# A change to a kernel

A Trainium2 kernel in Tile for eight cores. Each change is traced through the code before it is run; then its result is given, and at the end why.

## The inputs

From the reference program:

~~~python
D_MODEL = 1024
BATCH = 1
SEQ = 512
DEPTH = 1
N_HEADS = 16
HEAD_DIM = 64
N_KV = 4
HPG = N_HEADS // N_KV
ATTN_DIM = N_HEADS * HEAD_DIM
KV_DIM = N_KV * HEAD_DIM
CMP_BLOCK = 32
CMP_STRIDE = 16
CMP_HIDDEN = 256
SEL_BLOCK = 64
N_SEL = 16
WINDOW = 512
Q_BLOCK = 128
FORCE_BONUS = 1e4
LRU_WIDTH = 1024
LRU_BLOCKS = 16
LRU_BW = LRU_WIDTH // LRU_BLOCKS
CONV_W = 4
LRU_C = 8.0
D_FF = -(-8 * D_MODEL // 768) * 256
IN_DIM = ATTN_DIM + 6 * KV_DIM + 3 * N_HEADS + 2 * LRU_WIDTH + 2 * D_MODEL
EPS = 1e-6
kernel_name = "hybrid_nsa_rglru_gated_block"
~~~

The reference program's inputs, by name, type and shape, before any split over the cores:

~~~text
x: bfloat16 [1, 512, 1024]
norm1_g: bfloat16 [1, 1024]
w_in: bfloat16 [1, 1024, 6704]
q_norm_g: bfloat16 [1, 64]
k_norm_g: bfloat16 [1, 3, 64]
cmp_pos_k: bfloat16 [1, 32, 64]
cmp_w1_k: bfloat16 [1, 32, 64, 256]
cmp_b1_k: bfloat16 [1, 256]
cmp_w2_k: bfloat16 [1, 256, 64]
cmp_b2_k: bfloat16 [1, 64]
cmp_pos_v: bfloat16 [1, 32, 64]
cmp_w1_v: bfloat16 [1, 32, 64, 256]
cmp_b1_v: bfloat16 [1, 256]
cmp_w2_v: bfloat16 [1, 256, 64]
cmp_b2_v: bfloat16 [1, 64]
conv_w: bfloat16 [1, 4, 1, 1024]
conv_b: bfloat16 [1, 1024]
lru_wa: bfloat16 [1, 16, 64, 64]
lru_ba: bfloat16 [1, 1024]
lru_wi: bfloat16 [1, 16, 64, 64]
lru_bi: bfloat16 [1, 1024]
lru_lambda: bfloat16 [1, 1024]
w_o_attn: bfloat16 [1, 1024, 1024]
w_o_lru: bfloat16 [1, 1024, 1024]
w_out: bfloat16 [1, 1024, 1024]
norm2_g: bfloat16 [1, 1024]
w_gate: bfloat16 [1, 1024, 2816]
w_up: bfloat16 [1, 1024, 2816]
w_down: bfloat16 [1, 2816, 1024]
~~~

## The kernel

This version passes the check below. Parts that the changes do not touch are left out, as marked.

~~~python
import numpy as np
import ml_dtypes
import concourse.bass as bass
from concourse import mybir
C8 = ("core_a", "core_b", "hbm")
A = mybir.ActivationFunctionType
ALU = mybir.AluOpType
BF = mybir.dt.bfloat16
F16 = mybir.dt.float16
F32 = mybir.dt.float32
EPS = 1e-6
NH = 2
TH = 512 // NH
QT = TH // 128
def input_shard_spec():
    return {
        "conv_w": (None, None, None, C8),
        "conv_b": (None, C8),
        "lru_wa": (None, C8, None, None),
        "lru_ba": (None, C8),
        "lru_wi": (None, C8, None, None),
        "lru_bi": (None, C8),
        "lru_lambda": (None, C8),
        "w_o_attn": (None, None, C8),
        "w_o_lru": (None, None, C8),
        "w_out": (None, None, C8),
# ... lines 27 to 33 stand in the diff
    ident = np.eye(128, dtype=np.float32)
    bones = np.zeros((128, 128), np.float32)
    bones[:64, :64] = 1.0 / 64
    bones[64:, 64:] = 1.0 / 64
    cend = np.arange(31) * 16 + 31
    cb = np.concatenate([ident, bones], 1).astype(ml_dtypes.bfloat16)
    kk = np.arange(-384, 128)
    krel = np.where(kk[None, :] <= p[:, None], kk[None, :], -1e32).astype(np.float32)
    tq = np.arange(4)[None, :, None] * 128 + p[:, None, None]
    crel = np.where(cend[None, None, :] <= tq, cend[None, None, :], -1e32).astype(np.float32)
    tt = np.zeros((128, 32), np.float32)
    tt[:31, :31] = np.eye(31)
    tt[31, :31] = 1.0
    cf = np.concatenate([krel, crel.reshape(128, 124), tt], 1).astype(np.float32)
    sl = np.power(2.0, -8.0 * np.arange(1, 17) / 16).astype(np.float32)
    per = np.zeros((8, 128, 2), np.float32)
# ... lines 50 to 55 stand in the diff
        self.sems = list(cc.sems)
    def __call__(self, ev, src, pattern, how="repeat"):
        s = self.sems.pop(0)
        n = self.cc.remote_dma_broadcast_einops(ev, src, remote_sem=s, **{how: pattern})
        self.cc.wait_inc(s, n, acquire=[ev])
def kernel(tc, ins, outs):
    nc = tc.nc
    cb_np, cf_np, per_np = _tables()
# ... lines 64 to 66 left out
    V, S, P, T, D = nc.vector, nc.scalar, nc.gpsimd, nc.tensor, nc.sync
    with tc.sbuf_pool(name="w", bufs=1) as wp, tc.sbuf_pool(name="t", bufs=2) as tp, \
            tc.psum_pool(name="ps", bufs=1) as pp:
        def W(shape, dt, name):
            return wp.tile(shape, dt, name=name)
        ev_l = W([128, 8, 512], BF, "ev_l")
        ev = {"l": ev_l}
        for h in range(NH):
# ... lines 75 to 82 stand in the diff
def _body(tc, ins, outs, W, tp, pp, ev, xchg, cb_d, cf_d, per_d):
    nc = tc.nc
    V, S, P, T, D = nc.vector, nc.scalar, nc.gpsimd, nc.tensor, nc.sync
    def tmp(shape, dt, name, bufs=2, tag=None):
        return tp.tile(shape, dt, name=name, tag=tag or name, bufs=bufs)
    def k1(shape, dt, name):
        return tmp(shape, dt, name, 10, "k1")
    def big(shape, dt, name):
        return tmp(shape, dt, name, 3, "big")
    def wt(name):
        return tmp([128, 8, 128], BF, name, 7, "wt")
    def mm(shape=(128, 512), dt=F32):
        return pp.tile(list(shape), dt, name="mm", tag="mm", bufs=6)
    def after(inst, other):
        tc.add_manual_dep(inst.ins, other.ins.name, mybir.DependencyInfo(
            mybir.DependencyClass.Sync, mybir.DependencyReason.DATA), reason="group activation tables")
    pid = D.partition_id()
    grp = pid // 2
    def small(name, shape, src, dt=BF):
        t = W(shape, dt, name)
        D.dma_start(out=t[:], in_=src)
        return t
    def col1(src):
        return src.rearrange("(p o) -> p o", o=1)
    def wcols(name, c0):
        t = wt(name)
        D.dma_start(out=t[:], in_=win[:, :, bass.ds(pid * 128 + c0, 128)])
        return t
# ... lines 111 to 114 left out
        D.dma_start(out=t[:], in_=src)
# ... lines 116 to 119 left out
    D.dma_start(out=x_sb[:, 0], in_=xin[:, 0])
    cb = W([128, 256], BF, "cb")
    D.dma_start(out=cb[:], in_=cb_d[:])
    ident, bones = cb[:, 0:128], cb[:, 128:256]
    for i in range(1, 4):
        D.dma_start(out=x_sb[:, i], in_=xin[:, i])
    g1 = small("g1", [128, 8], ins["norm1_g"][0].rearrange("(k p) -> p k", p=128))
    wq = wcols("wq", 0)
    gq = W([128, 1], BF, "gq")
    for h in range(2):
        D.dma_start(out=gq[64 * h:64 * h + 64], in_=col1(ins["q_norm_g"][0]))
    gk = small("gk", [128, 1], ins["k_norm_g"][0, 1:3].rearrange("a (p o) -> (a p) o", o=1))
    wkk = wt("wkk")
    kvpair(wkk, 2, 4)
    lam = small("lam", [128, 1], col1(ins["lru_lambda"][0]))
    wl = wcols("wl", 2608)
    cw = small("cw", [128, 4], ins["conv_w"][0, :, 0, :].rearrange("i p -> p i"))
# ... lines 137 to 158 stand in the diff
        for h in range(2 if n == "k" else 1):
            D.dma_start(out=w2[n][:, :, 64 * h:64 * h + 64],
                        in_=ins["cmp_w2_" + n][0].rearrange("(h p) d -> p h d", p=128))
    wm = [wcols("wm0", 4656)]
    wm.append(wcols("wm1", 5680))
    wol = wload(wt("wol"), ins["w_o_lru"][0].rearrange("(k p) n -> p k n", p=128))
    gc = W([128, 1], BF, "gc")
    b2k = W([128, 1], BF, "b2k")
    for h in range(2):
        r = slice(64 * h, 64 * h + 64)
        D.dma_start(out=gc[r], in_=col1(ins["k_norm_g"][0, 0]))
        D.dma_start(out=b2k[r], in_=col1(ins["cmp_b2_k"][0]))
    b2v = small("b2v", [1, 64], ins["cmp_b2_v"][:, :])
    woa = wload(wt("woa"), ins["w_o_attn"][0].rearrange("(k p) n -> p k n", p=128))
    xo = small("xo", [128, 4, 128], xin[:, :, bass.ds(pid * 128, 128)])
    g2 = small("g2", [128, 1], col1(ins["norm2_g"][0]))
# ... lines 175 to 183 stand in the diff
    epst = W([128, 1], F32, "epst")
    V.memset(epst[:], EPS)
    ones = W([128, 128], BF, "ones")
    V.memset(ones[:], 1.0)
    onesf = W([128, 128], F32, "onesf")
    P.memset(onesf[:], 1.0)
    zw = W([128, 512], BF, "zw")
    V.memset(zw[:], 0.0)
    pw = mm()
    for _ in range(14):
        T.matmul(pw[:], zw[:, 0:128], zw[:], start=True, stop=True)
    S.preload_act_table_set("natural_log_exp_and_others")
    ssa = W([128, 4], F32, "ssa")
    ssb = W([128, 4], F32, "ssb")
    r1 = W([128, 4], F32, "r1")
    dgr = W([128, 4, 128], F16, "dgr")
    g1f = W([128, 8], F32, "g1f")
    for i in range(4):
        ja = tmp([128, 512], BF, "ja", 3, "sq")
        S.activation(ja[:], x_sb[:, i, 0:512], A.Square, accum_out=ssa[:, i:i + 1])
        jb = tmp([128, 512], BF, "jb", 3, "sq")
        V.tensor_tensor_reduce(out=jb[:], in0=x_sb[:, i, 512:1024], in1=x_sb[:, i, 512:1024], scale=1.0,
                               scalar=0.0, op0=ALU.mult, op1=ALU.add, accum_out=ssb[:, i:i + 1])
        ci = slice(i, i + 1)
        V.tensor_scalar(ssb[:, ci], ssb[:, ci], 1.0 / 1024, EPS, op0=ALU.mult, op1=ALU.add)
        S.activation(r1[:, ci], ssa[:, ci], A.Ln, scale=1.0 / 1024, bias=ssb[:, ci])
        S.activation(r1[:, ci], r1[:, ci], A.Exp, scale=-0.5)
        V.tensor_scalar(dgr[:, i], ident, r1[:, ci], None, op0=ALU.mult)
    P.tensor_copy(g1f[:], g1[:])
    for i2 in range(2):
        for k2 in range(4):
            pt = mm([128, 2, 256])
            for a in range(2):
                for i in range(2):
                    ti = 2 * i2 + i
# ... lines 219 to 221 left out
            ts = slice(256 * i2, 256 * i2 + 256)
            if k2 % 2 == 0:
                V.tensor_tensor(hT[:, 2 * k2:2 * k2 + 2, ts], pt[:],
                                g1[:, 2 * k2:2 * k2 + 2].rearrange("p (a o) -> p a o", o=1).broadcast_to([128, 2, 256]),
                                op=ALU.mult)
            else:
                for a in range(2):
                    k = 2 * k2 + a
                    S.activation(hT[:, k, ts], pt[:, a], A.Copy, scale=g1f[:, k:k + 1])
    def proj(w):
        p = mm()
        for k in range(8):
            last = T.matmul(p[:], w[:, k], hT[:, k], start=k == 0, stop=k == 7)
        return p
    gqs = W([128, 1], F32, "gqs")
# ... lines 237 to 242 stand in the diff
    for a, raw in enumerate((war, wir)):
        for b in range(2):
            r = slice(64 * b, 64 * b + 64)
            P.tensor_copy(wai[r, a, r], raw[r])
    dgc = W([128, 4, 128], BF, "dgc")
    for i in range(4):
        P.tensor_scalar(dgc[:, i], ident, cw[:, i:i + 1], None, op0=ALU.mult)
    kb2 = W([128, 2, 512], F32, "kb2")
    cb2 = W([128, 2, 4, 31], F32, "cb2")
    for h in range(2):
        P.tensor_scalar(kb2[:, h], krel, per[:, h:h + 1], None, op0=ALU.mult)
# ... lines 254 to 268 stand in the diff
        return rr
    def hn_scale(p, rr, gain, out, n=512):
        V.scalar_tensor_tensor(out, p[:, :n], gain, rr[:, :n], op0=ALU.mult, op1=ALU.mult)
    vt = W([128, 4, 128], BF, "vt")
    gts = W([128, 4, 6], F32, "gts")
    def values(i2):
        pv = mm([128, 2, 134])
        for i in range(2):
# ... lines 277 to 282 stand in the diff
    hu = W([128, 2, 2, 31], F32, "hu")
    hid = W([128, 2, 2, 31], BF, "hid")
    kb = [W([128, 16, 32], BF, "kb" + n) for n in "kv"]
# ... lines 286 to 292 stand in the diff
        eng(dst[:, :, 8:16], src[:, 16:512].rearrange("p (n j l) -> p l n j", j=8, l=2)[:, l])
    def positions():
# ... lines 295 to 300 stand in the diff
        ph = mm([32, 256])
# ... lines 302 to 310 stand in the diff
        for f in range(2):
            T.matmul(pht[:, f, 0:31], hs[:, 128 * f:128 * f + 128], tt[0:32, 0:31], start=True, stop=True)
        return pht
    def hidden_bias(a, pht):
        for f in range(2):
            V.tensor_scalar(hx[:, a, f], pht[:, f, 0:31], b1f[a][:, f:f + 1], None, op0=ALU.add)
    def gelu_in():
        V.tensor_tensor(hu[:], hx[:], hx[:], op=ALU.mult)
        V.tensor_scalar(hu[:], hu[:], 0.044715, 1.0, op0=ALU.mult, op1=ALU.add)
        V.tensor_tensor(hu[:], hu[:], hx[:], op=ALU.mult)
        V.tensor_scalar(hu[:], hu[:], -27.0, None, op0=ALU.max)
    def gelu_act():
        S.activation(hu[:], hu[:], A.Exp, scale=-1.5957691216057308)
        S.activation(hu[:], hu[:], A.Ln, bias=1.0)
        S.activation(hu[:], hu[:], A.Exp, scale=-1.0)
    def gelu_out():
        V.tensor_tensor(hid[:], hx[:], hu[:], op=ALU.mult)
# ... lines 328 to 345 stand in the diff
        def __init__(self, i, h):
            self.i, self.h, self.n = i, h, 128 * (i + 1)
            self.hf, u = divmod(i, QT)
            self.hr = slice(64 * h, 64 * h + 64)
            self.us = slice(128 * u, 128 * u + 128)
        def scores(self):
            i, n = self.i, self.n
            self.pS = [mm() for _ in range(2)]
            for b in range(2):
                T.matmul(self.pS[b][:, 0:n], qT[self.hr, 128 * i:128 * i + 128], kT[b][self.h][self.hr, 0:n],
# ... lines 356 to 370 stand in the diff
                             accum_out=self.sm[:, b:b + 1])
# ... lines 372 to 394 stand in the diff
                    js = slice(128 * j, 128 * j + 128)
                    T.matmul(po[self.hf][self.hr, self.us], vt[:, j, 64 * b:64 * b + 64], self.pt[b][:, js],
                             start=False, stop=False)
    sbc = W([128, 2, 4, 31], F32, "sbc")
    nmc = W([128, 2, 4], F32, "nmc")
    smc = W([128, 2, 4], F32, "smc")
    pbc = W([128, 2, 4, 31], BF, "pbc")
    ptc = W([32, 2, 512], BF, "ptc")
    def wide(t):
        return t[:].rearrange("p h (i o) -> p h i o", o=1).broadcast_to([128, 2, 4, 31])
    def cmp_scores():
        out = []
        for h in range(2):
            hr = slice(64 * h, 64 * h + 64)
            psc = mm([128, 4, 32])
            for i in range(4):
                T.matmul(psc[:, i, 0:31], qT[hr, 128 * i:128 * i + 128], kcT[hr, 0:31], start=True, stop=True)
            out.append(psc)
        return out
    def cmp_rowmax(pscs):
        for h in range(2):
            V.tensor_tensor(sbc[:, h], pscs[h][:, :, 0:31], cb2[:, h], op=ALU.add)
        V.tensor_reduce(nmc[:], sbc[:], axis=mybir.AxisListType.X, op=ALU.min)
        V.tensor_scalar(nmc[:], nmc[:], 1e20, None, op0=ALU.min)
        V.tensor_tensor(sbc[:], sbc[:], wide(nmc), op=ALU.subtract)
    def cmp_exp():
        S.activation(sbc[:], sbc[:], A.Exp, scale=-1.0)
    def cmp_weights():
        V.tensor_reduce(smc[:], sbc[:], axis=mybir.AxisListType.X, op=ALU.add)
        V.tensor_scalar(smc[:], smc[:], 1e-30, None, op0=ALU.max)
        V.reciprocal(smc[:], smc[:])
        for h in range(2):
            V.tensor_tensor(smc[:, h], smc[:, h], gts[:, :, 3 * h:3 * h + 1].rearrange("p i o -> p (i o)"),
                            op=ALU.mult)
        V.tensor_tensor(pbc[:], sbc[:], wide(smc), op=ALU.mult)
    def cmp_trans():
        pct = mm([32, 2, 512], BF)
# ... lines 432 to 443 stand in the diff
    S.activation(sp[:, 1:2], lam[:], A.Abs)
    S.activation(sp[:, 1:2], sp[:, 1:2], A.Exp, scale=-1.0)
    S.activation(sp[:, 1:2], sp[:, 1:2], A.Ln, bias=1.0)
# ... lines 447 to 601 stand in the diff
    xoT = W([128, 512], F32, "xoT")
    def own_x():
        pxo = mm([128, 512], BF)
        for i in range(4):
            T.transpose(pxo[:, 128 * i:128 * i + 128], xo[:, i], ident)
        V.tensor_copy(xoT[:], pxo[:])
    idf = W([128, 128], F32, "idf")
    P.tensor_copy(idf[:], ident)
    ml = [W([128, TH], F32, f"ml{h}") for h in range(NH)]
    def merge_l(hf):
        sl = slice(hf * TH, hf * TH + TH)
        pl = mm([128, TH])
        for k in range(8):
            T.matmul(pl[:], wol[:, k], ev["l"][:, k, sl], start=k == 0, stop=k == 7)
        V.scalar_tensor_tensor(ml[hf][:], mg[1][:, sl], 1.0, pl[:], op0=ALU.add, op1=ALU.mult)
    def merge_a(hf):
        sl = slice(hf * TH, hf * TH + TH)
        pa = mm([128, TH])
        for k in range(8):
            T.matmul(pa[:], woa[:, k], ev["a", hf][:, k], start=k == 0, stop=k == 7)
# ... lines 622 to 624 left out
        V.tensor_tensor(mb[:], ma[:], ml[hf][:], op=ALU.add)
        xchg(ev["m", hf][:], mb[:], "R p f -> S p R f")
    x2 = [W([128, TH], F32, f"x2_{h}") for h in range(NH)]
    mine_x = [W([128, TH // 2 + QT], F32, f"mine_x{h}") for h in range(NH)]
    def out_x(hf):
        sl = slice(hf * TH, hf * TH + TH)
        p = mm([128, TH])
        for k in range(8):
            T.matmul(p[:], wout[:, k], ev["m", hf][:, k], start=k == 0, stop=k == 7)
        V.scalar_tensor_tensor(x2[hf][:], p[:], 0.5, xoT[:, sl], op0=ALU.mult, op1=ALU.add)
        V.tensor_scalar(mine_x[hf][:, 0:TH // 2].bitcast(BF), x2[hf][:], g2[:], None, op0=ALU.mult)
        sq = tmp([128, TH], BF, "sqx")
        S.activation(sq[:], x2[hf][:], A.Square)
        pq = mm([128, QT])
        for u in range(QT):
            T.matmul(pq[:, u:u + 1], sq[:, 128 * u:128 * u + 128], ones[:, 0:1], start=True, stop=True)
# ... lines 641 to 654 stand in the diff
        pr = mm([128, TH])
        T.matmul(pr[:], onesf[:], dr[:].rearrange("p a b -> p (a b)"), start=True, stop=True)
# ... lines 657 to 708 stand in the diff
    merge_a(0)
# ... lines 710 to 718 stand in the diff
~~~

## The check

Each version is built for the chip and then run in the instruction-level simulator with its race detector on. The run must end, and the outputs must be finite and agree with the reference within bounds. A version can fail by a data race, a semaphore race, a deadlock, NaN or inf, wrong values, a read of memory that it has not written, or a refusal by the build. The simulator fills memory that was never written with NaN and refuses most reads of bytes that still belong to an earlier tile. Tile gives a tile its slot at its first write; tiles of one tag take their slots in the order in which the code first writes them, while other ready work may be reordered; a deadlock over slots is found when the kernel is built.

## Change 1, to the kernel above

~~~diff
--- before.py
+++ after.py
@@ -27,7 +27,7 @@
         "norm2_g": (None, C8),
         "w_gate": (None, None, C8),
         "w_up": (None, None, C8),
-        "w_down": (None, C8, None),
+        "w_down": (None, None, C8),
     }
 def _tables():
     p = np.arange(128)
@@ -50,6 +50,20 @@
     for c in range(8):
         per[c] = -sl[2 * c:2 * c + 2]
     return cb, cf, per
+ORDER = """
+    pq/PE pk/PE sqq/ACT rmq/PE sqk/ACT px/PE rrq/ACT qT/DVE rmk/PE xbp/DVE pos/PE rrk/ACT pc/PE posc/DVE T1/ACT
+    kk/DVE conv/PE bl10/DVE bl00/ACT bl01/DVE pg/PE xc/ACT ksw/DVE bl11/DVE pr0/PE gg/ACT sc3/PE sc7/PE th0/ACT
+    rw3/DVE pr1/PE z/ACT rw7/DVE val0/PE th1/ACT val1/PE vt0/DVE T2/ACT t1a/POOL sc1/PE vt1/DVE sc6/PE t1b/POOL
+    av/ACT rw1/DVE hid1/PE gte/ACT om1/ACT gtr/DVE ex1/ACT om2/DVE ex3/ACT hid0/PE we1/DVE hs1/DVE dgb1/POOL
+    om3/ACT we3/DVE dga1/POOL rw6/DVE dga3/POOL ex7/ACT t1c/POOL ht1/PE pm1/PE hs0/DVE hb1/DVE dgb3/DVE ex6/ACT
+    scan/DVE we7/DVE ht0/PE tr3/PE mgr1/ACT hb0/DVE dgb7/POOL tr1/PE we6/DVE open/PE ea1/ACT sc0/PE eb3/ACT
+    gin/DVE dgb6/POOL ea3/ACT eb1/ACT dga6/POOL va3/PE va1/PE lru_o/DVE tr6/PE gact/ACT dga7/DVE sc2/PE rw0/DVE
+    ea6/ACT gout/DVE tr7/PE rw2/DVE eb6/ACT pkc/PE ex0/ACT kcb/DVE va6/PE ea7/DVE pvc/PE csq/ACT sc4/PE eb7/ACT
+    vc/DVE we0/DVE crm/PE rw4/DVE crr/ACT dgb0/POOL va7/PE ex2/ACT dga0/POOL sc5/PE kcT/DVE tr0/PE rw5/DVE csc/PE
+    eb0/ACT ex4/ACT we2/DVE pm0/PE crow/DVE dgb2/POOL ex5/ACT dga2/POOL we4/DVE cexp/ACT we5/DVE dga4/POOL ea0/ACT
+    mgr0/ACT cw/DVE va0/PE dga5/POOL tr2/PE eb2/ACT dgb4/POOL T3/ACT dgb5/POOL tr4/PE ea2/DVE ctr/PE eb4/DVE
+    tr5/PE ptc1/ACT ptc0/DVE va2/PE ea5/DVE ea4/ACT ae0/PE eb5/ACT aT0/DVE va4/PE mg/ACT va5/PE ae1/PE aT1/DVE
+"""
 class _Exchange:
     def __init__(self, cc):
         self.cc = cc
@@ -75,8 +89,10 @@
             ev["a", h] = W([128, 8, TH], BF, f"ev_a{h}")
             ev["m", h] = W([128, 8, TH], BF, f"ev_m{h}")
             ev["x", h] = W([128, 8, TH // 2 + QT], F32, f"ev_x{h}")
-            ev["d", h] = W([128, 8, TH], BF, f"ev_d{h}")
-            ev["o", h] = W([128, QT, 8, 128], BF, f"ev_o{h}")
+            for f in range(3):
+                ev["g", h, f] = W([128, 8, TH], BF, f"ev_g{h}{f}")
+            for u in range(QT):
+                ev["o", h, u] = W([128, 8, 128], BF, f"ev_o{h}{u}")
         with tc.collective(replica_groups=[list(range(8))], shared_outs=[e[:] for e in ev.values()],
                            sems=len(ev)) as cc:
             _body(tc, ins, outs, W, tp, pp, ev, _Exchange(cc), cb_d, cf_d, per_d)
@@ -137,22 +153,24 @@
     cbias = small("cbias", [128, 1], col1(ins["conv_b"][0]))
     wkc = wt("wkc")
     kvpair(wkc, 0, 1)
+    pos = {}
+    for n in "kv":
+        pos[n] = small("pos" + n, [16, 128], ins["cmp_pos_" + n][0].rearrange("(j l) d -> j (l d)", l=2))
     war = small("war", [128, 64], ins["lru_wa"][0].rearrange("b k j -> (b k) j"))
     wir = small("wir", [128, 64], ins["lru_wi"][0].rearrange("b k j -> (b k) j"))
     ba = small("ba", [128, 1], col1(ins["lru_ba"][0]))
     bi = small("bi", [128, 1], col1(ins["lru_bi"][0]))
-    wg_l = wcols("wg_l", 3632)
     per = small("per", [128, 2], per_d[bass.ds(pid, 1)].rearrange("a p n -> (a p) n"), F32)
     cf = small("cf", [128, 668], cf_d[:], F32)
     krel, crel, tt = cf[:, 0:512], cf[:, 512:636], cf[:, 636:668]
+    wg_l = wcols("wg_l", 3632)
     wv = W([128, 8, 134], BF, "wv")
     kvpair(wv, 3, 5)
     D.dma_start(out=wv[:, :, 128:134], in_=win[:, :, bass.ds(pid * 6 + 2560, 6)])
-    pos, w1, w2, b1 = {}, {}, {}, {}
+    w1, w2, b1 = {}, {}, {}
     for n in "kv":
         w1[n] = big([128, 16, 256], BF, "w1" + n)
         D.dma_start(out=w1[n][:], in_=ins["cmp_w1_" + n][0].rearrange("(j l) d f -> (l d) j f", l=2))
-        pos[n] = small("pos" + n, [16, 128], ins["cmp_pos_" + n][0].rearrange("(j l) d -> j (l d)", l=2))
         b1[n] = small("b1" + n, [128, 2], ins["cmp_b1_" + n][0].rearrange("(h p) -> p h", p=128))
     for n in "kv":
         w2[n] = W([128, 2, 128], BF, "w2" + n)
@@ -175,9 +193,10 @@
     wout = wload(wt("wout"), ins["w_out"][0].rearrange("(k p) n -> p k n", p=128))
     wga = wload(big([128, 8, 352], BF, "wga"), ins["w_gate"][0].rearrange("(k p) n -> p k n", p=128))
     wup = wload(big([128, 8, 352], BF, "wup"), ins["w_up"][0].rearrange("(k p) n -> p k n", p=128))
-    wdn = big([128, 3, 1024], BF, "wdn")
-    D.dma_start(out=wdn[:, 0:2], in_=ins["w_down"][0, 0:256].rearrange("(k p) n -> p k n", p=128))
-    D.dma_start(out=wdn[0:96, 2], in_=ins["w_down"][0, 256:352])
+    wdn = big([128, 8, 3, 128], BF, "wdn")
+    wds = ins["w_down"][0].rearrange("(r q) n -> q r n", q=352)
+    for f, (f0, fn) in enumerate(((0, 128), (128, 128), (256, 96))):
+        D.dma_start(out=wdn[0:fn, :, f], in_=wds[f0:f0 + fn])
     hT = W([128, 8, 512], F16, "hT")
     wai = W([128, 2, 128], BF, "wai")
     P.memset(wai[:], 0.0)
@@ -237,6 +256,8 @@
     P.tensor_scalar(gqs[:], gq[:], -0.125, None, op0=ALU.mult)
     sp = W([128, 6], F32, "sp")
     P.tensor_scalar(sp[:, 0:1], lam[:], -1.0, 0.0, op0=ALU.mult, op1=ALU.max)
+    cbf = W([128, 1], F32, "cbf")
+    P.tensor_copy(cbf[:], cbias[:])
     hb = W([128, 2], F32, "hb")
     P.tensor_scalar(hb[:, 0:1], ba[:], 0.5, None, op0=ALU.mult)
     P.tensor_scalar(hb[:, 1:2], bi[:], 0.5, None, op0=ALU.mult)
@@ -254,15 +275,17 @@
     for h in range(2):
         P.tensor_scalar(cb2[:, h].rearrange("p a b -> p (a b)"), crel, per[:, h:h + 1], None, op0=ALU.mult)
     M = mybir.EngineType
-    manual = tc.manual_schedule(engines={M.PE, M.Activation, M.DVE})
+    manual = tc.manual_schedule(engines={M.PE, M.Activation, M.DVE, M.Pool})
     manual.__enter__()
     def hn_square(p, n=512):
         sq = tmp([128, 512], BF, "sq", 3)
         S.activation(sq[:, :n], p[:, :n], A.Square)
         return sq
-    def hn_rsqrt(sq, n=512):
+    def hn_mean(sq, n=512):
         pm = mm()
         T.matmul(pm[:, :n], bones, sq[:, :n], start=True, stop=True)
+        return pm
+    def hn_rsqrt(pm, n=512):
         rr = tmp([128, 512], F32, "rr")
         S.activation(rr[:, :n], pm[:, :n], A.Ln, bias=epst[:])
         S.activation(rr[:, :n], rr[:, :n], A.Exp, scale=-0.5)
@@ -277,6 +300,8 @@
             for k in range(8):
                 ti = 2 * i2 + i
                 T.matmul(pv[:, i], hT[:, k, 128 * ti:128 * ti + 128], wv[:, k], start=k == 0, stop=k == 7)
+        return pv
+    def values_out(i2, pv):
         V.tensor_copy(vt[:, 2 * i2:2 * i2 + 2], pv[:, :, 0:128])
         V.tensor_scalar(gts[:, 2 * i2:2 * i2 + 2], pv[:, :, 128:134], -80.0, None, op0=ALU.max)
     hx = W([128, 2, 2, 31], F32, "hx")
@@ -286,7 +311,7 @@
     b1f = [W([128, 2], F32, "b1f" + n) for n in "kv"]
     for a, n in enumerate("kv"):
         P.tensor_copy(b1f[a][:], b1[n][:])
-    def blocks(a, l, eng):
+    def blocks(pc, a, l, eng):
         src = pc[64 * a:64 * a + 64]
         dst = kb[a][64 * l:64 * l + 64, :, 0:31].rearrange("p j n -> p n j")
         eng(dst[:, :, 0:8], src[:, 0:496].rearrange("p (n j l) -> p l n j", j=8, l=2)[:, l])
@@ -295,6 +320,8 @@
         pq = mm([128, 2, 16], BF)
         for a, n in enumerate("kv"):
             T.transpose(pq[:, a], pos[n][:], ident[0:16, 0:16])
+        return pq
+    def positions_out(pq):
         for a in range(2):
             V.tensor_copy(kb[a][:, :, 31:32].rearrange("p j o -> p (j o)"), pq[:, a])
     def hidden(a):
@@ -302,9 +329,9 @@
         for j in range(16):
             T.matmul(ph[:], kb[a][:, j], w1["kv"[a]][:, j], start=j == 0, stop=j == 15)
         return ph
-    def hidden_out(ph):
+    def hidden_out(ph, copy):
         hs = tmp([32, 256], F32, "hs")
-        V.tensor_copy(hs[:], ph[:])
+        copy(hs[:], ph[:])
         return hs
     def hidden_t(a, hs):
         pht = mm([128, 2, 32])
@@ -328,18 +355,17 @@
     kcb = W([128, 32], F32, "kcb")
     kcT = W([128, 32], F16, "kcT")
     vc = W([32, 64], BF, "vc")
-    def compressed():
+    def compressed_k():
         pkc = mm([128, 32])
         for f in range(2):
             T.matmul(pkc[:, 0:31], w2["k"][:, f], hid[:, 0, f], start=f == 0, stop=f == 1)
-        V.tensor_scalar(kcb[:, 0:31], pkc[:, 0:31], b2k[:], None, op0=ALU.add)
-        sq = hn_square(kcb, 31)
+        return pkc
+    def compressed_v():
         pvc = mm([32, 64])
         for f in range(2):
             T.matmul(pvc[0:31], hid[:, 1, f], w2["v"][:, f, 0:64], start=f == 0, stop=False)
         T.matmul(pvc[0:31], ones[0:1, 0:31], b2v[:], start=False, stop=True)
-        V.tensor_copy(vc[0:31], pvc[0:31])
-        return sq
+        return pvc
     po = [pp.tile([128, TH], F32, name=f"po{h}", tag=f"po{h}", bufs=1) for h in range(NH)]
     attT = [W([128, TH], BF, f"attT{h}") for h in range(NH)]
     class Item:
@@ -356,15 +382,15 @@
                          start=True, stop=True)
         def rowmax(self):
             n = self.n
-            self.nm = tmp([128, 2], F32, "nm", 4)
-            self.sb = [tmp([128, 512], F32, "sb", 4) for _ in range(2)]
+            self.nm = tmp([128, 2], F32, "nm", 9)
+            self.sb = [tmp([128, 512], F32, "sb", 6) for _ in range(2)]
             for b in range(2):
                 V.tensor_tensor_reduce(out=self.sb[b][:, 0:n], in0=self.pS[b][:, 0:n], in1=kb2[:, self.h, 512 - n:512],
                                        scale=1.0, scalar=3e38, op0=ALU.add, op1=ALU.min,
                                        accum_out=self.nm[:, b:b + 1])
         def exps(self):
             n = self.n
-            self.sm = tmp([128, 2], F32, "sm", 4)
+            self.sm = tmp([128, 2], F32, "sm", 9)
             self.pe = [k1([128, 512], F16, "pe") for _ in range(2)]
             for b in range(2):
                 S.activation(self.pe[b][:, 0:n], self.sb[b][:, 0:n], A.Exp, scale=-1.0, bias=self.nm[:, b:b + 1],
@@ -372,23 +398,22 @@
         def weights(self):
             V.tensor_scalar(self.sm[:], self.sm[:], 1e-30, None, op0=ALU.max)
             V.reciprocal(self.sm[:], self.sm[:])
-            self.dg = []
-            for b in range(2):
-                dg = tmp([128, 128], BF, "dg", 6)
-                P.tensor_scalar(dg[:], ident, self.sm[:, b:b + 1],
-                                gts[:, self.i, 3 * self.h + 1 + b:3 * self.h + 2 + b], op0=ALU.mult, op1=ALU.mult)
-                self.dg.append(dg)
+            self.dg = {}
+            self.pt = {}
+        def diag(self, b, eng):
+            self.dg[b] = tmp([128, 128], BF, "dg", 8)
+            eng.tensor_scalar(self.dg[b][:], ident, self.sm[:, b:b + 1],
+                              gts[:, self.i, 3 * self.h + 1 + b:3 * self.h + 2 + b], op0=ALU.mult, op1=ALU.mult)
         def trans(self):
             self.pT = [mm() for _ in range(2)]
             for b in range(2):
                 for j in range(self.i + 1):
                     js = slice(128 * j, 128 * j + 128)
                     T.matmul(self.pT[b][:, js], self.pe[b][:, js], self.dg[b][:], start=True, stop=True)
-        def evict(self):
+        def evict(self, b, copy):
             n = self.n
-            self.pt = [k1([128, 512], BF, "pt") for _ in range(2)]
-            V.tensor_copy(self.pt[0][:, 0:n], self.pT[0][:, 0:n])
-            S.copy(self.pt[1][:, 0:n], self.pT[1][:, 0:n])
+            self.pt[b] = k1([128, 512], BF, "pt")
+            copy(self.pt[b][:, 0:n], self.pT[b][:, 0:n])
         def values(self):
             for b in range(2):
                 for j in range(self.i + 1):
@@ -432,12 +457,12 @@
         for h in range(2):
             for i in range(4):
                 T.transpose(pct[0:31, h, 128 * i:128 * i + 128], pbc[:, h, i], ident)
-        for h in range(2):
-            (V.tensor_copy if h == 0 else S.copy)(ptc[0:31, h], pct[0:31, h])
+        return pct
     def att_end(hf):
         for h in range(2):
             hr = slice(64 * h, 64 * h + 64)
             T.matmul(po[hf][hr], vc[0:31], ptc[0:31, h, hf * TH:hf * TH + TH], start=False, stop=True)
+    def att_out(hf):
         V.tensor_copy(attT[hf][:], po[hf][:])
         xchg(ev["a", hf][:], attT[hf][:], "R p f -> S p R f")
     it = [Item(i, h) for i in range(4) for h in range(2)]
@@ -447,155 +472,183 @@
     P.tensor_tensor(sp[:, 2:3], sp[:, 0:1], sp[:, 1:2], op=ALU.add)
     P.tensor_scalar(sp[:, 3:4], sp[:, 2:3], 4.0, None, op0=ALU.mult)
     P.tensor_scalar(sp[:, 4:5], sp[:, 2:3], -4.0, None, op0=ALU.mult)
-    pq = proj(wq)
-    sqq = hn_square(pq)
-    pk = proj(wkk)
-    sqk = hn_square(pk)
-    qT = W([128, 512], F16, "qT")
-    rrq = hn_rsqrt(sqq)
-    px = proj(wl)
-    hn_scale(pq, rrq, gqs[:], qT[:])
-    kk = W([128, 512], F16, "kk")
-    rrk = hn_rsqrt(sqk)
-    S.preload_act_table_set("gelu_apprx_tanh_and_others")
     xbp = W([128, 516], BF, "xbp")
     P.memset(xbp[:, 0:4], 0.0)
-    V.tensor_copy(xbp[:, 4:516], px[:])
-    pc = proj(wkc)
-    hn_scale(pk, rrk, gk[:], kk[:])
+    qT = W([128, 512], F16, "qT")
+    kk = W([128, 512], F16, "kk")
     ksw = W([128, 512], F16, "ksw")
-    V.tensor_copy(ksw[64:128], kk[0:64])
-    V.tensor_copy(ksw[0:64], kk[64:128])
     kT = [[kk, ksw], [ksw, kk]]
-    blocks(0, 0, V.tensor_copy)
-    blocks(0, 1, S.copy)
-    pxc = mm()
-    for i in range(4):
-        T.matmul(pxc[:], dgc[:, i], xbp[:, 1 + i:513 + i], start=i == 0, stop=i == 3)
     xc = W([128, 512], BF, "xc")
-    V.tensor_scalar(xc[:], pxc[:], cbias[:], None, op0=ALU.add)
-    positions()
-    blocks(1, 0, V.tensor_copy)
-    blocks(1, 1, S.copy)
-    pg = proj(wg_l)
     gg = W([128, 512], BF, "gg")
-    S.activation(gg[:], pg[:], A.Gelu_apprx_tanh)
     th = [W([128, 512], F32, f"th{a}") for a in range(2)]
-    for a in range(2):
-        pr = mm()
-        T.matmul(pr[:], wai[:, a], xc[:], start=True, stop=True)
-        S.activation(th[a][:], pr[:], A.Tanh, scale=0.5, bias=hb[:, a:a + 1])
     z = W([128, 512], F32, "z")
-    S.activation(z[:], th[0][:], A.Tanh, scale=sp[:, 3:4], bias=sp[:, 3:4])
-    S.preload_act_table_set("natural_log_exp_and_others")
-    it[0].scores()
-    it[1].scores()
-    it[0].rowmax()
-    it[1].rowmax()
-    values(0)
-    values(1)
-    for h in range(NH):
-        T.matmul(po[h][:], zw[:, 0:128], zw[:, 0:TH], start=True, stop=False)
     av = W([128, 512], F32, "av")
     om = W([128, 512], F32, "om")
-    t1 = th[1]
-    P.tensor_tensor(t1[:], th[1][:], xc[:], op=ALU.mult)
-    P.tensor_tensor(t1[:], t1[:], xc[:], op=ALU.add)
-    hsc = z
+    t1, hsc = th[1], z
     lru_o = W([128, 512], BF, "lru_o")
-    it[0].exps()
-    S.activation(gts[:], gts[:], A.Exp, scale=-1.0)
-    it[1].exps()
-    V.tensor_scalar(gts[:], gts[:], 1.0, None, op0=ALU.add)
-    V.reciprocal(gts[:], gts[:])
-    it[2].scores()
-    it[3].scores()
-    it[0].weights()
-    it[1].weights()
-    ph = hidden(0)
-    it[2].rowmax()
-    S.activation(av[:], th[0][:], A.Exp, scale=sp[:, 4:5], bias=sp[:, 4:5])
-    S.activation(om[:], av[:], A.Square)
-    it[3].rowmax()
-    it[2].exps()
-    V.scalar_tensor_tensor(om[:], om[:], 1.0, z[:], op0=ALU.add, op1=ALU.mult)
-    V.tensor_scalar(om[:], om[:], 1e-18, None, op0=ALU.max)
-    S.activation(om[:], om[:], A.Ln, scale=0.25)
-    S.activation(om[:], om[:], A.Exp, scale=0.5)
-    hs = hidden_out(ph)
-    it[0].trans()
-    it[0].evict()
-    it[1].trans()
-    it[1].evict()
-    it[3].exps()
-    it[2].weights()
-    ph = hidden(1)
-    pht = hidden_t(0, hs)
-    hidden_bias(0, pht)
-    V.tensor_tensor(t1[:], t1[:], om[:], op=ALU.mult)
-    it[3].weights()
-    V.tensor_tensor_scan(hsc[:], av[:], t1[:], 0.0, ALU.mult, ALU.add)
-    it[0].values()
-    it[1].values()
-    it[2].trans()
-    it[2].evict()
-    hs = hidden_out(ph)
-    it[3].trans()
-    it[3].evict()
-    pht = hidden_t(1, hs)
-    hidden_bias(1, pht)
-    gelu_in()
-    gelu_act()
-    V.tensor_tensor(lru_o[:], hsc[:], gg[:], op=ALU.mult)
-    xchg(ev["l"][:], lru_o[:], "R p f -> S p R f")
-    it[4].scores()
-    it[4].rowmax()
-    it[2].values()
-    it[3].values()
-    gelu_out()
-    it[4].exps()
-    it[5].scores()
-    sqc = compressed()
-    it[5].rowmax()
-    rrc = hn_rsqrt(sqc, 31)
-    it[4].weights()
-    it[5].exps()
-    hn_scale(kcb, rrc, gc[:], kcT[:, 0:31], 31)
-    it[6].scores()
-    pscs = cmp_scores()
-    it[4].trans()
-    it[6].rowmax()
-    cmp_rowmax(pscs)
-    it[4].evict()
-    cmp_exp()
-    it[5].weights()
-    it[6].exps()
-    it[7].scores()
-    cmp_weights()
-    it[4].values()
-    it[5].trans()
-    it[5].evict()
-    it[7].rowmax()
-    cmp_trans()
-    it[6].weights()
-    att_end(0)
-    it[7].exps()
     mgr = [W([128, 512], F16, f"mgr{a}") for a in range(2)]
     mg = [W([128, 512], BF, f"mg{a}") for a in range(2)]
-    it[5].values()
-    it[6].trans()
-    it[6].evict()
-    it[7].weights()
-    V.tensor_copy(mgr[0][:], proj(wm[0])[:])
-    it[6].values()
-    it[7].trans()
-    it[7].evict()
-    S.preload_act_table_set("silu_and_others")
-    it[7].values()
-    att_end(1)
-    S.activation(mg[0][:], mgr[0][:], A.Tanh, scale=0.5)
-    S.activation(mg[1][:], proj(wm[1])[:], A.Tanh, scale=0.5)
-    back2 = S.preload_act_table_set("natural_log_exp_and_others")
+    v = {}
+    steps = {}
+    elem = {"DVE": V, "POOL": P}
+    cp = {"DVE": V.tensor_copy, "ACT": S.copy}
+    def step(f):
+        steps[f.__name__] = f
+        return f
+    def keep(name, f):
+        def run(e):
+            v[name] = f()
+        steps[name] = run
+    keep("pq", lambda: proj(wq))
+    keep("pk", lambda: proj(wkk))
+    keep("px", lambda: proj(wl))
+    keep("pc", lambda: proj(wkc))
+    keep("pg", lambda: proj(wg_l))
+    for a in "01":
+        keep("pm" + a, lambda a=int(a): proj(wm[a]))
+        steps["mgr" + a] = lambda e, a=a: cp[e](mgr[int(a)][:], v["pm" + a][:])
+    for n in "qk":
+        keep("sq" + n, lambda n=n: hn_square(v["p" + n]))
+        keep("rm" + n, lambda n=n: hn_mean(v["sq" + n]))
+        keep("rr" + n, lambda n=n: hn_rsqrt(v["rm" + n]))
+    @step
+    def qT_(e):
+        hn_scale(v["pq"], v["rrq"], gqs[:], qT[:])
+    @step
+    def kk_(e):
+        hn_scale(v["pk"], v["rrk"], gk[:], kk[:])
+    @step
+    def ksw_(e):
+        V.tensor_copy(ksw[64:128], kk[0:64])
+        V.tensor_copy(ksw[0:64], kk[64:128])
+    @step
+    def T1(e):
+        S.preload_act_table_set("gelu_apprx_tanh_and_others")
+    @step
+    def T2(e):
+        S.preload_act_table_set("natural_log_exp_and_others")
+    @step
+    def T3(e):
+        S.preload_act_table_set("silu_and_others")
+    @step
+    def xbp_(e):
+        cp[e](xbp[:, 4:516], v["px"][:])
+    for a in range(2):
+        for l in range(2):
+            steps[f"bl{a}{l}"] = lambda e, a=a, l=l: blocks(v["pc"], a, l, cp[e])
+    @step
+    def conv(e):
+        v["conv"] = mm()
+        for i in range(4):
+            T.matmul(v["conv"][:], dgc[:, i], xbp[:, 1 + i:513 + i], start=i == 0, stop=i == 3)
+    @step
+    def xc_(e):
+        if e == "DVE":
+            V.tensor_scalar(xc[:], v["conv"][:], cbias[:], None, op0=ALU.add)
+        else:
+            S.activation(xc[:], v["conv"][:], A.Identity, bias=cbf[:])
+    @step
+    def gg_(e):
+        S.activation(gg[:], v["pg"][:], A.Gelu_apprx_tanh)
+    def gate_proj(a):
+        p = mm()
+        T.matmul(p[:], wai[:, a], xc[:], start=True, stop=True)
+        return p
+    for a in "01":
+        keep("pr" + a, lambda a=int(a): gate_proj(a))
+        steps["th" + a] = lambda e, a=a: S.activation(th[int(a)][:], v["pr" + a][:], A.Tanh, scale=0.5,
+                                                      bias=hb[:, int(a):int(a) + 1])
+    @step
+    def z_(e):
+        S.activation(z[:], th[0][:], A.Tanh, scale=sp[:, 3:4], bias=sp[:, 3:4])
+    @step
+    def t1a(e):
+        P.tensor_tensor(t1[:], th[1][:], xc[:], op=ALU.mult)
+    @step
+    def t1b(e):
+        P.tensor_tensor(t1[:], t1[:], xc[:], op=ALU.add)
+    @step
+    def t1c(e):
+        elem[e].tensor_tensor(t1[:], t1[:], om[:], op=ALU.mult)
+    @step
+    def av_(e):
+        S.activation(av[:], th[0][:], A.Exp, scale=sp[:, 4:5], bias=sp[:, 4:5])
+    @step
+    def om1(e):
+        S.activation(om[:], av[:], A.Square)
+    @step
+    def om2(e):
+        V.scalar_tensor_tensor(om[:], om[:], 1.0, z[:], op0=ALU.add, op1=ALU.mult)
+        V.tensor_scalar(om[:], om[:], 1e-18, None, op0=ALU.max)
+    @step
+    def om3(e):
+        S.activation(om[:], om[:], A.Ln, scale=0.25)
+        S.activation(om[:], om[:], A.Exp, scale=0.5)
+    @step
+    def scan(e):
+        V.tensor_tensor_scan(hsc[:], av[:], t1[:], 0.0, ALU.mult, ALU.add)
+    @step
+    def lru_o_(e):
+        elem[e].tensor_tensor(lru_o[:], hsc[:], gg[:], op=ALU.mult)
+        xchg(ev["l"][:], lru_o[:], "R p f -> S p R f")
+    keep("pos", positions)
+    steps["posc"] = lambda e: positions_out(v["pos"])
+    for a in "01":
+        keep("hid" + a, lambda a=int(a): hidden(a))
+        steps["hs" + a] = lambda e, a=a: v.__setitem__("hs" + a, hidden_out(v["hid" + a], cp[e]))
+        keep("ht" + a, lambda a=a: hidden_t(int(a), v["hs" + a]))
+        steps["hb" + a] = lambda e, a=a: hidden_bias(int(a), v["ht" + a])
+        keep("val" + a, lambda a=int(a): values(a))
+        steps["vt" + a] = lambda e, a=a: values_out(int(a), v["val" + a])
+    steps["gin"] = lambda e: gelu_in()
+    steps["gact"] = lambda e: gelu_act()
+    steps["gout"] = lambda e: gelu_out()
+    keep("pkc", compressed_k)
+    keep("pvc", compressed_v)
+    steps["kcb"] = lambda e: V.tensor_scalar(kcb[:, 0:31], v["pkc"][:, 0:31], b2k[:], None, op0=ALU.add)
+    keep("csq", lambda: hn_square(kcb, 31))
+    keep("crm", lambda: hn_mean(v["csq"], 31))
+    keep("crr", lambda: hn_rsqrt(v["crm"], 31))
+    steps["kcT"] = lambda e: hn_scale(kcb, v["crr"], gc[:], kcT[:, 0:31], 31)
+    steps["vc"] = lambda e: V.tensor_copy(vc[0:31], v["pvc"][0:31])
+    keep("csc", cmp_scores)
+    steps["crow"] = lambda e: cmp_rowmax(v["csc"])
+    steps["cexp"] = lambda e: cmp_exp()
+    steps["cw"] = lambda e: cmp_weights()
+    keep("ctr", cmp_trans)
+    for h in range(2):
+        steps[f"ptc{h}"] = lambda e, h=h: cp[e](ptc[0:31, h], v["ctr"][0:31, h])
+    @step
+    def gte(e):
+        S.activation(gts[:], gts[:], A.Exp, scale=-1.0)
+    @step
+    def gtr(e):
+        V.tensor_scalar(gts[:], gts[:], 1.0, None, op0=ALU.add)
+        V.reciprocal(gts[:], gts[:])
+    @step
+    def open_(e):
+        for h in range(NH):
+            T.matmul(po[h][:], zw[:, 0:128], zw[:, 0:TH], start=True, stop=False)
+    for n, one in enumerate(it):
+        steps[f"sc{n}"] = lambda e, o=one: o.scores()
+        steps[f"rw{n}"] = lambda e, o=one: o.rowmax()
+        steps[f"ex{n}"] = lambda e, o=one: o.exps()
+        steps[f"we{n}"] = lambda e, o=one: o.weights()
+        for b, c in enumerate("ab"):
+            steps[f"dg{c}{n}"] = lambda e, o=one, b=b: o.diag(b, elem[e])
+            steps[f"e{c}{n}"] = lambda e, o=one, b=b: o.evict(b, cp[e])
+        steps[f"tr{n}"] = lambda e, o=one: o.trans()
+        steps[f"va{n}"] = lambda e, o=one: o.values()
+    for h in range(NH):
+        steps[f"ae{h}"] = lambda e, h=h: att_end(h)
+        steps[f"aT{h}"] = lambda e, h=h: att_out(h)
+    @step
+    def mg_(e):
+        for a in range(2):
+            S.activation(mg[a][:], mgr[a][:], A.Tanh, scale=0.5)
+    for entry in ORDER.split():
+        name, e = entry.split("/")
+        steps.get(name, steps.get(name + "_"))(e)
     manual.__exit__(None, None, None)
     manual = tc.manual_schedule(engines={M.PE})
     manual.__enter__()
@@ -641,14 +694,12 @@
         V.tensor_copy(mine_x[hf][:, TH // 2:], pq[:])
         xchg(ev["x", hf][:], mine_x[hf][:], "R p f -> S p R f")
     FT = [(0, 128), (128, 128), (256, 96)]
-    dn2 = W([128, NH, 8, TH], BF, "dn2")
-    r2e = []
     def rms2(hf):
         ex = ev["x", hf]
         s2 = tmp([128, QT], F32, "s2")
         V.tensor_reduce(s2[:], ex[:, :, TH // 2:].rearrange("p r u -> p u r"), axis=mybir.AxisListType.X, op=ALU.add)
-        after(S.activation(s2[:], s2[:], A.Ln, scale=1.0 / 1024, bias=epst[:]), back2)
-        r2e.append(S.activation(s2[:], s2[:], A.Exp, scale=-0.5))
+        P.tensor_scalar(s2[:], s2[:], 1.0 / 1024, EPS, op0=ALU.mult, op1=ALU.add)
+        P.tensor_scalar(s2[:], s2[:], -0.5, None, op0=ALU.pow)
         dr = k1([128, QT, 128], F32, "dr")
         for u in range(QT):
             V.tensor_scalar(dr[:, u], idf[:], s2[:, u:u + 1], None, op0=ALU.mult)
@@ -657,52 +708,49 @@
         rb = k1([128, TH], F32, "rb")
         S.copy(rb[:], pr[:])
         return rb
-    def ffn(hf, rb):
-        dn = dn2[:, hf]
-        ex = ev["x", hf]
-        at = tmp([128, 3, TH], BF, "at")
-        exb = ex[:, :, 0:TH // 2].bitcast(BF)
-        for f, (f0, fn) in enumerate(FT):
-            pg = mm([128, TH])
-            for k in range(8):
-                T.matmul(pg[0:fn], wga[:, k, f0:f0 + fn], exb[:, k], start=k == 0, stop=k == 7)
-            pu = mm([128, TH])
-            for k in range(8):
-                T.matmul(pu[0:fn], wup[:, k, f0:f0 + fn], exb[:, k], start=k == 0, stop=k == 7)
-            gr = k1([128, TH], F32, "gr")
-            V.tensor_tensor(gr[0:fn], pg[0:fn], rb[0:fn], op=ALU.mult)
-            sg = tmp([128, TH], BF, "sg")
-            si = S.activation(sg[0:fn], gr[0:fn], A.Silu)
-            for one in r2e:
-                after(si, one)
-            ur = k1([128, TH], F32, "ur")
-            V.tensor_tensor(ur[0:fn], pu[0:fn], rb[0:fn], op=ALU.mult)
-            V.tensor_tensor(at[0:fn, f], sg[0:fn], ur[0:fn], op=ALU.mult)
-        for s in range(8):
-            pd = mm([128, TH])
-            for f, (f0, fn) in enumerate(FT):
-                T.matmul(pd[:], wdn[0:fn, f, 128 * s:128 * s + 128], at[0:fn, f], start=f == 0, stop=f == 2)
-            if s % 2:
-                V.tensor_copy(dn[:, s], pd[:])
-            else:
-                S.copy(dn[:, s], pd[:])
-        xchg(ev["d", hf][:], dn, "R p S f -> S p R f", "rearrange")
-    def finish(hf):
-        xh = k1([128, 2, TH], BF, "xh")
-        V.tensor_copy(xh[:, 0], x2[hf][:])
-        V.tensor_tensor(xh[:, 1], x2[hf][:], xh[:, 0], op=ALU.subtract)
-        fo = W([128, QT, 128], BF, f"fo{hf}")
-        pf = mm([128, QT, 128])
-        for u in range(QT):
-            us = slice(128 * u, 128 * u + 128)
+    def gate_up(hf, f):
+        f0, fn = FT[f]
+        exb = ev["x", hf][:, :, 0:TH // 2].bitcast(BF)
+        pg = mm([128, TH])
+        for k in range(8):
+            T.matmul(pg[0:fn], wga[:, k, f0:f0 + fn], exb[:, k], start=k == 0, stop=k == 7)
+        pu = mm([128, TH])
+        for k in range(8):
+            T.matmul(pu[0:fn], wup[:, k, f0:f0 + fn], exb[:, k], start=k == 0, stop=k == 7)
+        return pg, pu
+    def act(hf, f, pgu, rb):
+        pg, pu = pgu
+        fn = FT[f][1]
+        gr = k1([128, TH], F32, "gr")
+        V.tensor_tensor(gr[0:fn], pg[0:fn], rb[0:fn], op=ALU.mult)
+        sg = tmp([128, TH], BF, "sg")
+        S.activation(sg[0:fn], gr[0:fn], A.Silu)
+        ur = k1([128, TH], F32, "ur")
+        V.tensor_tensor(ur[0:fn], pu[0:fn], rb[0:fn], op=ALU.mult)
+        at = ats[hf][f]
+        V.tensor_tensor(at[0:fn], sg[0:fn], ur[0:fn], op=ALU.mult)
+        xchg(ev["g", hf, f][:], at[:], "R p f -> S p R f")
+    xh = [W([128, 2, TH], BF, f"xh{hf}") for hf in range(NH)]
+    def split_x2(hf):
+        V.tensor_copy(xh[hf][:, 0], x2[hf][:])
+        V.tensor_tensor(xh[hf][:, 1], x2[hf][:], xh[hf][:, 0], op=ALU.subtract)
+    def down(hf, u):
+        us = slice(128 * u, 128 * u + 128)
+        pf = mm([128, 128])
+        for r in range(2):
+            T.matmul(pf[:], xh[hf][:, r, us], ident, start=r == 0, stop=False)
+        for f, (_, fn) in enumerate(FT):
             for r in range(8):
-                T.matmul(pf[:, u], ev["d", hf][:, r, us], ident, start=r == 0, stop=False)
-            for r in range(2):
-                T.matmul(pf[:, u], xh[:, r, us], ident, start=False, stop=r == 1)
+                T.matmul(pf[:], ev["g", hf, f][0:fn, r, us], wdn[0:fn, r, f], start=False, stop=f == 2 and r == 7)
+        fo = W([128, 128], BF, f"fo{hf}{u}")
         V.tensor_copy(fo[:], pf[:])
-        xchg(ev["o", hf][:], fo[:], "R p t f -> S p t R f")
-        D.dma_start(out=outs[0][0, hf * TH:hf * TH + TH].rearrange("(u p) d -> p u d", p=128),
-                    in_=ev["o", hf][:].rearrange("p u r f -> p u (r f)"))
+        e = ev["o", hf, u]
+        xchg(e[:], fo[:], "R p f -> S p R f")
+        t0 = hf * TH + 128 * u
+        D.dma_start(out=outs[0][0, t0:t0 + 128], in_=e[:].rearrange("p r f -> p (r f)"))
+    ats = [[W([128, TH], BF, f"at{hf}{f}") for f in range(3)] for hf in range(NH)]
+    for hf in range(NH):
+        P.memset(ats[hf][2][96:128], 0.0)
     merge_l(0)
     merge_l(1)
     own_x()
@@ -710,9 +758,18 @@
     merge_a(1)
     out_x(0)
     out_x(1)
-    rbs = [rms2(0), rms2(1)]
-    ffn(0, rbs[0])
-    ffn(1, rbs[1])
-    finish(0)
-    finish(1)
+    split_x2(0)
+    split_x2(1)
+    pgu = gate_up(0, 0)
+    rbs = [rms2(0)]
+    act(0, 0, pgu, rbs[0])
+    pgu = gate_up(0, 1)
+    rbs.append(rms2(1))
+    act(0, 1, pgu, rbs[0])
+    act(0, 2, gate_up(0, 2), rbs[0])
+    for f in range(3):
+        act(1, f, gate_up(1, f), rbs[1])
+    for hf in range(NH):
+        for u in range(QT):
+            down(hf, u)
     manual.__exit__(None, None, None)
~~~

### Trace

1. Hunks in order.
 - `w_down` shards its last axis.
 - The string `ORDER` is added.
 - `ev["d"]` is replaced by six `ev["g",h,f]`, and `ev["o"]` splits by u.
 - `pos` loads move earlier, and `wg_l` moves after `cf`.
 - `wdn` becomes `[128,8,3,128]`.
 - `cbf` is added, and Pool joins the manual engines.
 - Helpers are split into allocate and evict parts; `nm`/`sm` take 9 bufs, `sb` 6, `dg` 8.
 - The middle section becomes named steps run from `ORDER`.
 - `rms2` uses Pool `pow` instead of ACT Ln and Exp.
 - The FFN tail gathers `at` before the down product, and `xh` and `ats` become W tiles.

2. w_down. `D_FF` = 11·256 = 2816 = 8·352. The local slice is [2816,128], and `"(r q) n -> q r n", q=352` gives [352,8,128]. Pieces 0..128, 128..256 and 256..352 match `wdn[0:fn, :, f]` as [fn,8,128]. The column shard is the one `w_out` already has. Shapes agree.

3. Name lookup. Does every token resolve? `qT`, `kk`, `ksw`, `xbp`, `xc`, `gg`, `z`, `av`, `lru_o`, `open` and `mg` come through `name + "_"`, the rest directly. `cp` knows DVE and ACT, `elem` knows DVE and POOL. `xbp/DVE`, `bl00/ACT`, `mgr1/ACT`, `hs1/DVE`, `dga7/DVE`, `t1c/POOL` and `lru_o/DVE` all hit. Loop lambdas bind by default arguments. Items 0..7 each have sc, rw, ex, we, dga, dgb, tr, ea, eb and va.

4. PSUM slots: "mm" has 6, and the two `po` banks make 8. Live tiles in order:
 - First trips: pq, pk, rmq, px = 4; rrq and qT leave 2; rmk 3; xbp 2; pos 3; rrk 2; pc 3; posc 2; kk 1; conv and pg 3; xc and bl11 leave pg.
 - pr0 2, gg 1, sc3 3, sc7 5, th0 4, rw3 2, pr1 3, rw7 1.
 - Middle: val1, sc1, vt1, sc6 gives 4; rw1 2; hid1 and hid0 4; hs1 3; rw6 1; ht1 and pm1 3; hs0 and hb1 1; ht0 2; tr3 4; mgr1 and hb0 2; tr1 4; ea1 3; sc0 5; eb3, ea3, eb1 leave 2; tr6 4; sc2 6.
 - `rw0` follows and frees two before `tr7` asks for two. rw0 reads only sc0 and `kb2`, so nothing later blocks it. tr7 then reaches 5 after ea6.
 - Last: tr4 3, ea2 2, ctr 3, eb4 2, tr5 4. The peak is exactly 6, so no slot cycle.

5. Other tags. `sb`: rw3, rw7, rw1 = 6, then ex1 and ex3 free four before rw6; never 7. `k1`: ex1, ex3, ex7, ex6 = 8; tr3 and tr1 leave 4; four evicts give 8; later peak 8 of 10. `dg` never passes 4 or so of 8. `nm`/`sm` have 9 for 8 items. `sq` has 3 for sqq, sqk, csq. `rr` holds rrq until qT, before rrk.

6. Data order. Does each read follow its write in the trace? tr3 follows dga3 and dgb3; tr4 follows dga4 and dgb4; va4 follows eb4 and ea4; va5 follows ea5 and eb5. ae0 follows va3, va1, va0, va2; ae1 follows va6, va7, va4, va5. `open` precedes va3. `gtr` precedes dgb1. `kcT` precedes csc, `vc` and both ptc precede ae0. `hsc = z`: om2 reads z before `scan` overwrites it. `kb` columns 0:31 come from four `bl` and column 31 from `posc`, all before hid1. No unwritten read is found.

7. ACT tables. Between T1 and T2 stand Identity, Gelu, Tanh and copies; after T2 Exp, Ln, Square and copies; after T3 Tanh and copies, and in the tail Square and Silu. `cexp`, `ex5` and `crr` precede T3. With `rms2` off ACT, the removed `back2`, `r2e` and `after` calls leave no printed user. The Trainium skill's page "ScalarE: Activation LUTs" says cheap functions such as identity ride in every set, and the back end places loads anyway.

8. Pool. The diagonal's two pointer scalars, `sm` and `gts`, are both F32. `s2`, `pow`, `cbf` and `ats` are all in SBUF, never PSUM. `pow` gives (mean+eps)^-0.5, the earlier formula; the Trainium skill does not say whether Pool takes `pow`. In manual order Pool's `b1f` copies wait for DMAs that depend on no later Pool work. `t1c` waits for om3, which waits for om2 and av; no cycle.

9. DMA loads and big slots. `wup` and `wdn` wait for `w1` tiles, freed by hid1 and hid0. Everything the hidden steps need is loaded earlier on the sync queue; no wait comes back.

10. Semaphores. `len(ev)` = 1+2+2+2+6+4 = 17. Pops are l, a×2, m×2, x×2, g×6 and o×4 = 17. Each exchange has its own semaphore and its own `ev`.

11. FFN tail. PE order: gate_up(0,0) takes 2 banks, which act frees, and rms2(0) 1, which its own copy to `rb` frees; the last trip takes 2 banks, which act frees. `at` for f=2 writes rows 0:96, and `P.memset(ats[hf][2][96:128], 0.0)` fills the rest before sending. In `down`, `start` sits on the first xh matmul and `stop` on f=2, r=7: 2+24 matmuls in one group, in a private bank. Output [tokens,128] = x2 transposed plus the sum over 2816 rows; `fo` gathers as r f = 1024 columns. Values agree, with fewer bf16 roundings than partial sums had.

12. Space in bytes per partition. Growth: g 24576 − d 8192 − `dn2` 8192 + xh 2048 + sb 4096 + dg 512 + small, near 15 KB. The visible W tiles: ev 65664; constants and loads with small vectors, about 8340; hT through dgr 11520; dgc through gts 7232; hidden and compressed 3608; attT and cmp 4624; step buffers 21512; tail 13840; small scalars 140: about 136480. The tags: wt 14336, big 24576, k1 10240, sq 3072, rr 4096, hs 2048, sb 12288, dg 2048, sg and sqx 2048, small 160: about 74910. Sum about 211390 against the about 208 KiB the SBUF page gives.

13. What remains outside that sum: `x_sb` (8192 if bf16) and `ma`, `mb`, whose lines are left out. If `x_sb` is its own W tile the total passes the limit; if it sits in a "big" slot, whose size is 8192 as well, the sum may just fit. The printed lines do not decide this.

14. Weighing: ordering, slots, names, semaphores and arithmetic all close. The riskiest new access is the gathered `ev["g", hf, f][0:fn, r, us]` in `down`, closed by the exchange's acquire and by `ats` being fully written. The open danger is a build refusal for space, or for Pool `pow`. A pass is the likelier forecast, with refusal second.

Verdict before the run: it passes the check (chance of passing: 66 in 100).

### Result

The version was refused by the build.

~~~text
AssertionError: tensor_scalar on nc.gpsimd: op0=pow and op1=bypass must each be one of bypass, add, subtract, mult, max, min, is_equal, is_gt, is_ge, is_le, is_lt, the Pool engine's TENSOR_SCALAR op set (neuron-cc: NCC_IXCG966 "Instruction engine check failed (Pool)"; a bit-vector op pair is a Vector-engine-only form there, NCC_IBIR766). not_equal and the bit-vector ops run on nc.vector.tensor_scalar; divide, pow, mod and abs_max on neither engine's tensor_scalar
~~~

## Trying a fix

The message refuses `tensor_scalar on nc.gpsimd` with `op0=pow` and `op1=bypass`: `pow` is outside the Pool engine's set, and by its last sentence on neither engine's tensor_scalar. The change set this off in `rms2` with `P.tensor_scalar(s2[:], s2[:], -0.5, None, op0=ALU.pow)`. Steps 8 and 14 left the operation open as a danger. Moving the line to `V` would be refused too. A repair has to supply (sum/1024 + EPS)^-0.5 by accepted operations. ScalarE's `Ln` with that scale and the bias `epst`, then `Exp` with scale -0.5, is the formula used before and in `hn_rsqrt`. It also replaces the mult-add line, which only fed `pow`. No other printed line uses `pow`; the steps, gathers and down product stay.

~~~diff
--- before.py
+++ after.py
@@ -699,6 +699,6 @@
         s2 = tmp([128, QT], F32, "s2")
         V.tensor_reduce(s2[:], ex[:, :, TH // 2:].rearrange("p r u -> p u r"), axis=mybir.AxisListType.X, op=ALU.add)
-        P.tensor_scalar(s2[:], s2[:], 1.0 / 1024, EPS, op0=ALU.mult, op1=ALU.add)
-        P.tensor_scalar(s2[:], s2[:], -0.5, None, op0=ALU.pow)
+        S.activation(s2[:], s2[:], A.Ln, scale=1.0 / 1024, bias=epst[:])
+        S.activation(s2[:], s2[:], A.Exp, scale=-0.5)
         dr = k1([128, QT, 128], F32, "dr")
         for u in range(QT):
~~~

Both activations were accepted in the version before the change, on the same tile and bias, so the refusal closes. They follow `T3`, and `Silu` now alternates with them; a table load is placed wherever the set changes, as the earlier version already needed for `Silu`. No tile is added. The refusal came while the code was being traced, so slot and space checks had yet to run: the total near 211390 of about 212,800 bytes is the main remaining risk. Chance of passing: 66 in 100.

The patched version was refused by the build.

~~~text
ValueError: Not enough space for pool "t" with 74.625 kb per partition, max_allocated=0 in MemoryType.SB. There was 73.84375 kb per partition left
Pool allocated at kernel.py:82
~~~

### A second try, on top of the first

The first fault is gone: tracing now passes `rms2`, and a space fault that it hid shows. Pool "t" asks for 74.625 kb and 73.84375 kb are left, so 0.78125 kb, or 800 bytes per partition, are missing. Step 13 left this sum open. The change raised `sb` from 4 to 6 slots of 2048 bytes and `dg` from 6 to 8 of 256, beside larger W tiles. A repair has to free 800 bytes without shortening a queue that `ORDER` leans on. `sqx` owns a tag of two 512-byte slots, written only in `out_x`, after the last `sq` tile, that of `csq`, was written. Putting it in tag "sq", three slots of 1024 bytes, frees 1024 bytes. Cutting `sb` or `dg` could bring a slot deadlock instead.

~~~diff
--- before.py
+++ after.py
@@ -687,5 +687,5 @@
         V.scalar_tensor_tensor(x2[hf][:], p[:], 0.5, xoT[:, sl], op0=ALU.mult, op1=ALU.add)
         V.tensor_scalar(mine_x[hf][:, 0:TH // 2].bitcast(BF), x2[hf][:], g2[:], None, op0=ALU.mult)
-        sq = tmp([128, TH], BF, "sqx")
+        sq = tmp([128, TH], BF, "sqx", 3, "sq")
         S.activation(sq[:], x2[hf][:], A.Square)
         pq = mm([128, QT])
~~~

The request falls by 1024 bytes to 73.625 kb, 224 bytes under the 73.84375 kb left. The `sq` slots keep their size and count, since `sqx` is smaller. Their earlier readers, the `hn_mean` matmuls, stand before `out_x` in the PE order, so no slot cycle arises. The slot order in `ORDER` is unchanged, but its deadlock check and the simulator run have not yet been reached and remain the risk. Chance of passing: 77 in 100.

The patched version passed the check.

The first run confirms that pow was the first fault and that a lack of space lay behind it. The last run, not made on a chip, confirms `Ln`/`Exp` with the shared "sq" slots. The patch cures both faults for the check. It gives up one part of the change, `rms2` without `Ln` and `Exp` on ScalarE, and ties `sqx` to the three "sq" slots. `sg`, two slots of 512 bytes, could have moved instead; no run tested that.

## Why change 1 failed

The first rule comes from the message alone: an ALU operation has to be in the op set of the instruction form on its engine. Before the change, `A.Ln` and `A.Exp` on ScalarE kept `rms2` clear of it.

The second rule is that all tags' slots, at their largest tile, and all W tiles share the 208 KiB that the Trainium skill's SBUF page gives. Before the change, smaller exchange buffers and fewer `sb` and `dg` slots kept within it.

On a chip. The build refuses this version, so no program exists and nothing reaches a chip.

The trace in hindsight. Step 8 went wrong. It checked dtypes, memories and the formula of `pow`, but left the deciding question, whether Pool takes it, unanswered. Step 14 named both refusals as open dangers, yet ranked a pass above them. Step 7 says that `rms2` is off ACT, which is too wide: only `Ln` and `Exp` left it, and `S.copy(rb[:], pr[:])` stays on ScalarE. That slip did not bear on either refusal.

The printed code gave a warning. Every printed Pool `tensor_scalar` of the earlier kernel uses only mult or max, and no printed line of it uses pow on any engine. `add` in a Pool `tensor_scalar` and `A.Identity` on ScalarE were also new, but the message lists `add`, and identity is among the functions in every table set.

The space danger of steps 12 and 13 was real. The growth recounts to 14848 bytes and the exchange buffers to 65664, as the trace has them. The tag sum falls short of the pool's 76416 bytes. Step 12's 160 bytes of small tiles take `nm`, `sm` and `s2` unpadded; at 32 bytes a slot they take 640. The other 1024 bytes are likely the left-out `mb`.

The W tiles leave 73.84375 kb of about 208, so they take about 137,200 bytes, about 700 above step 12's figure. That is too little for an 8192-byte `x_sb`, which therefore likely sits in a "big" slot, step 13's milder case, and even that did not fit. The PSUM walk of step 4 recounts to a peak of 6, and the patched version met no deadlock over slots.

To carry over. When a change moves arithmetic from ScalarE activations to a Pool `tensor_scalar`, check each `op0` and `op1` against that instruction's op set on that engine; an operation with no precedent in the passing kernel and no listed support is a serious risk of refusal. When a space sum ends within a few KiB of the limit, pad every small tile to its slot and count the left-out tiles before forecasting a pass.
